# A change to a kernel

A Trainium2 kernel in raw Bass. Each change is traced through the code before it is run; then its result is given, and at the end why.

## The inputs

From the reference program:

~~~python
D_MODEL = 1024
BATCH = 1
SEQ = 256
DEPTH = 2
N_MIXERS = 2
CONV_WIDTH = 3
ATTN_GROUPS = ((128, 1), (512, 4), (2048, 16))
N_GROUPS = len(ATTN_GROUPS)
HEADS_PER_GROUP = 5
HEAD_DIM = 64
ATTN_WIDTH = N_GROUPS * HEADS_PER_GROUP * HEAD_DIM
ROPE_THETA = 10000.0
D_FF = 2816
N_EXPERTS = 8
TOP_K = 2
D_FF_EXPERT = 2816
RMS_EPS = 1e-6
N_EVEN = (DEPTH + 1) // 2
N_ODD = DEPTH // 2
CTX_LEN = 256
GRID_W = 64
N_EVEN_2 = (DEPTH + 1) // 2
N_ODD_2 = DEPTH // 2
EPS = 1e-6
ML_HEADS = 4
ML_DQK = 128
ML_DV = 128
ML_CHUNK = 64
ML_QK_W = ML_HEADS * ML_DQK
ML_W = ML_HEADS * ML_DV
ML_GATES = 4 * ML_HEADS
GLA_HEADS = 4
GLA_DK = 64
GLA_DV = 128
GLA_LR = 16
GLA_TAU = 16.0
GLA_CHUNK = 32
GLA_QK_W = GLA_HEADS * GLA_DK
GLA_W = GLA_HEADS * GLA_DV
MIX_W = ML_W + GLA_W
IN_SIZES = (ML_QK_W, ML_QK_W, ML_W, ML_W, ML_GATES, GLA_QK_W, GLA_QK_W, GLA_W, GLA_W, 2 * GLA_LR)
IN_WIDTH = sum(IN_SIZES)
RW_HEAD = 64
RW_HEADS = D_MODEL // RW_HEAD
RW_DECAY_LR = 64
RW_A_LR = 64
def setup_inputs(seed=0):
    out = dict(first_inputs(seed))
    for name, value in second_inputs(seed + 1).items():
        if name != "x":
            out[name + "_2"] = value
    return out
def setup_inputs(seed=0):
    import zlib
    import numpy as np
    out = dict(_drawn_inputs(seed))
    spreads = {}
    factors = {'ffn_conv_b_2': 6.811,
     'ev_conv_b_2': 33.261,
     'ev_gla_b_2': 4.989,
     'ev_head_g_2': 64.0,
     'rw_w1_2': 8.0,
     'rw_w2_2': 8.0,
     'rw_a0_2': 4.938,
     'rw_a1_2': 5.036,
     'rw_a2_2': 4.935}
    for name, (base, spread) in spreads.items():
        noise = np.random.default_rng([zlib.crc32(name.encode()), seed]).standard_normal(out[name].shape)
        drawn = base * np.exp(spread * noise) if base else spread * noise
        out[name] = jnp.asarray(drawn.astype(out[name].dtype))
    for name, factor in factors.items():
        out[name] = (out[name] * factor).astype(out[name].dtype)
    return out
~~~

## The kernel

This version passes the check below. Parts that the changes do not touch are left out, as marked.

~~~python
import numpy as np
import concourse.bass as bass
from concourse import mybir
F32 = mybir.dt.float32
I32 = mybir.dt.int32
U32 = mybir.dt.uint32
ALU = mybir.AluOpType
ACT = mybir.ActivationFunctionType
AX = mybir.AxisListType
P = 128
D = 1024
KD = D // P
S = 256
T = 2 * S
F = 2816
KF = F // P
# ... lines 17 to 23 left out
LAT = slice(S, T)
CTX = slice(0, S)
GRID_W = 64
CH = 64
# ... lines 28 to 34 left out
    at, out = 0, {}
# ... lines 36 to 42 left out
U_UP, U_DOWN = 22, 11
# ... lines 44 to 46 left out
WIDE = 512
class Signal:
    def __init__(self, nc, name):
        self.sem = nc.alloc_semaphore(name)
        self.base = 0
    def at(self, n):
        return self.base + n
class Share:
    def __init__(self, sem, base):
        self.sem, self.base = sem, base
    def at(self, n):
        return self.base + n
class Link:
    def __init__(self, signal, eng):
        self.s, self.eng, self.n, self.turn, self.per = signal, eng, 0, None, 0
# ... lines 62 to 81 left out
class Kernel:
    def __init__(self, nc, aps):
# ... lines 84 to 86 left out
        self.X = sb("X", [P, KD, T])
        self.H = sb("H", [P, KD, T])
        self.W = sb("W", [P, 16384])
# ... lines 90 to 95 left out
        self.ps = nc.alloc_psum_tensor("ps", [P, 8, 512], F32)
# ... lines 97 to 102 left out
        self.hat = sb("hat", [P, 4, P])
# ... lines 104 to 128 left out
    def shared(self, name, n):
        if name not in self.by_name:
            self.by_name[name] = Signal(self.nc, name)
        s = self.by_name[name]
        s.base += n
        return Share(s.sem, s.base - n)
# ... lines 135 to 149 left out
def parts_of_pairs(unit):
    q, end = 4 * unit, 4 * unit + 4
    while q < end:
        pair, at = divmod(q, KF // 2)
        n = min(end - q, KF // 2 - at)
        yield pair, at, n, q % 4, at + n == KF // 2
        q += n
class Plan:
    def __init__(self, owner, more=0, seven=0, early=0, first=1, paired=None):
        self.product, self.paired = {}, paired
# ... lines 160 to 188 left out
        self.total = n
    def at(self, u):
        return self.place[0, u]
    def beside(self, u):
        i, last = self.place[0, u] + 1, len(self.order)
        while i < last and self.order[i][0] == 1:
            yield i, self.order[i][1]
            i += 1
# ... lines 197 to 199 left out
def refill(k, sp, unit_done, n_units, turn=None, per=0, total_units=None, ahead=None, first=0):
# ... lines 201 to 210 left out
def gemm(k, pe, n_out, kt, rhs, out, before, signals, first=0, turn=None, rounds=0, plan=None, ada=None, ready=None,
         abreast=1, shared_bank=False, more=None):
# ... lines 213 to 216 left out
        at = u if plan is None else plan.at(u)
# ... lines 218 to 233 left out
class Modulation:
    def __init__(self, k, groups, c, width, bank, done=None):
        self.k, self.groups, self.c, self.width, self.bank = k, groups, c, width, bank
        self.done = done or k.mm
        self.units = groups * KD // 4
        self.at = 7 if width == 1 else 22
        part = self.at + 32
        first = 0 if width == 1 else 312
        self.spread = k.spread[:, first:first + KD * part].rearrange("p (k n) -> p k n", k=KD)
# ... lines 243 to 256 left out
class Several:
    def __init__(self, *each):
        self.each = each
        self.units = sum(m.units for m in each)
        self.done = each[0].done if each else None
# ... lines 262 to 266 left out
class Filling:
    def __init__(self, k, ada, place):
        self.k, self.ada, self.place, self.given = k, ada, place, 0
        self.done, self.base = ada.done, ada.done.base
        self.done.base += ada.units
# ... lines 272 to 281 left out
    def wait(self, eng, n=None):
        eng.wait_ge(self.done.sem, self.base + (self.ada.units if n is None else n))
def stage_start(k, ada, rms):
# ... lines 285 to 287 left out
    with nc.Block() as block:
        @block.sync
        def _(sp):
# ... lines 291 to 294 left out
            sp.dma_start(k.X[:, :, LAT], k.a["tokens"][:, :, LAT]).then_inc(k.dma.sem, 16)
# ... lines 296 to 304 left out
        def _(pe):
# ... lines 306 to 311 stand in the diff
            act.activation(k.cs[:, :], k.vec[:, VEC["c"].start:VEC["c2"].stop], ACT.Silu).then_inc(k.act.sem, 1)
            act.wait_ge(k.dma.sem, 48)
            for o in range(KD):
                rms.square(act, o, k.X[:, o, LAT])
# ... lines 316 to 330 left out
class Finish:
    def __init__(self, k, ada, rows, tail, bank=5):
        self.k, self.ada, self.rows, self.tail, self.bank = k, ada, rows, tail, bank
        self.copied, self.turned, self.taken = (k.shared("modulation_" + n, 1) for n in ("copied", "turned", "taken"))
        self.n = ada.width * ada.groups
# ... lines 336 to 346 left out
    def vector(self, dve):
        k = self.k
        link = Link(k.dvel, dve)
        dve.wait_ge(self.turned.sem, self.turned.at(1))
        self.tail(dve, link, k.ps[:, self.bank, 0:4 * self.n].rearrange("p (s o h) -> p o s h", s=4, h=self.ada.width))
        link.close()
        dve.sem_inc(self.taken.sem, 1)
# ... lines 354 to 388 left out
def ada1(k, bank, groups=6, done=None):
    return Modulation(k, groups, 0, 1, bank, done)
def ada2(k, bank, done=None):
    return Modulation(k, 12, 8, 2, bank, done)
class Rms:
    COLUMNS, SPREAD = 4, 5
    def __init__(self, k, name, blocks, at, squares=KD):
        self.k, self.blocks = k, blocks
        self.squares = k.shared(f"{name}_squares", squares)
        self.sums, self.mean, self.root, self.inverse, self.spread = (
            k.shared(f"{name}_{n}", 1) for n in ("sums", "mean", "root", "inverse", "spread"))
        self.own = slice(min(blocks), max(blocks) + 1)
        self.r = k.sm[:, at:at + NB]
        self.first = True
    def add_up(self, pe, x, blocks):
        for n, b in enumerate(blocks):
            mm = pe.matmul(self.k.ps[:, self.COLUMNS, b:b + 1], lhsT=x[:, n * P:(n + 1) * P], rhs=self.k.ones[:, 0:1],
                           start=self.first, stop=True, skip_group_check=True)
            self.first = False
        return mm
    def invert(self, dve):
        own = self.own
        dve.wait_ge(self.sums.sem, self.sums.at(1))
# ... lines 412 to 427 left out
class ContextSums:
    def __init__(self, k):
        self.k = k
        self.tiles = [k.W[:, 12288 + S * i:12288 + S * (i + 1)] for i in range(KD)]
        self.squares, self.added = (k.shared(f"context_{n}", c) for n, c in (("squares", KD), ("added", KD - 1)))
    def scalar(self, act):
        for i in range(KD):
            act.activation(self.tiles[i], self.k.X[:, i, CTX], ACT.Square).then_inc(self.squares.sem, 1)
    def pool(self, pool):
        for i in range(1, KD):
            pool.wait_ge(self.squares.sem, self.squares.at(i + 1))
            if i > 1:
                pool.wait_ge(self.added.sem, self.added.at(i - 1))
            pool.tensor_tensor(self.tiles[0], self.tiles[0], self.tiles[i], ALU.add).then_inc(self.added.sem, 1)
    def tensor(self, pe, rms):
# ... lines 443 to 451 stand in the diff
        if o >= 2:
# ... lines 453 to 467 stand in the diff
    def __init__(self, k, sq, total):
        super().__init__(k, LAT, sq, total)
        self.own = slice(0, NB)
        self.kept = k.sm[:, 420:422]
# ... lines 472 to 477 left out
class EarlyContext:
    def __init__(self, k, scale, shift):
        self.k, self.scale, self.shift = k, scale, shift
        self.tiles = [k.const[:, 3 * P + i * S:3 * P + (i + 1) * S] for i in range(KD - 1)] + [k.reset[:, 0:S]]
        self.normed, self.copied = k.shared("context_normed", KD), k.shared("context_copied", KD)
    def spread(k):
        return k.ps[:, 3, 0:S]
    def vector(self, dve):
        k = self.k
        for i in range(KD):
            dve.tensor_tensor(self.tiles[i], k.X[:, i, CTX], EarlyContext.spread(k), ALU.mult).then_inc(self.normed.sem, 1)
# ... lines 489 to 495 left out
class Ahead(Beside):
    SUMS = 7
    def __init__(self, k, cols, sq, total, xy, yy):
        super().__init__(k, cols, sq, total)
        n = cols.stop - cols.start
        self.cols, self.n = cols, n
        self.crossed, self.cross_sums = k.shared("crossed", 4), k.shared("cross_sums", 1)
        self.xy, self.yy = [x[:, 0:n] for x in xy], [x[:, 0:n] for x in yy]
        self.first_cross = True
    def cross(self, dve, link, o, Y):
        y = Y[:, o, 0:self.n]
        at = 2 if o == 0 else o % 2
# ... lines 508 to 533 left out
    def add_totals(self, pe):
        pe.wait_ge(self.added.sem, self.added.at(KD - 2))
        self.add_up(pe, self.total, self.blocks)
        pe.wait_ge(self.crossed.sem, self.crossed.at(2))
        self.cross_up(pe, self.xy[2], 0)
        self.cross_up(pe, self.yy[2], NB)
    def add_last(self, pe):
        pe.wait_ge(self.squares.sem, self.squares.at(KD))
        self.add_up(pe, self.sq[1], self.blocks).then_inc(self.sums.sem, 1)
        pe.wait_ge(self.crossed.sem, self.crossed.at(3))
        self.cross_up(pe, self.xy[1], 0)
        pe.wait_ge(self.crossed.sem, self.crossed.at(4))
        self.cross_up(pe, self.yy[1], NB).then_inc(self.cross_sums.sem, 1)
class Weighed(Ahead):
    SQUARES = 4
    def __init__(self, k, cols, sq, xy):
        Rms.__init__(self, k, "beside", range(cols.start // P, cols.stop // P), 400)
        self.cols, self.n = cols, cols.stop - cols.start
        self.sq, self.xy = [x[:, 0:self.n] for x in sq], [x[:, 0:self.n] for x in xy]
        self.crossed, self.cross_sums = k.shared("crossed", 2), k.shared("cross_sums", 1)
        self.first_cross = True
        self.weighed, self.weights = k.shared("weighed", KD - 1), k.shared("weights_known", 1)
        self.two = k.sm[:, 424:440].rearrange("p (o n) -> p o n", n=2)
        self.first_weighed = True
# ... lines 558 to 561 left out
    def square(self, act, o, src):
        if o >= self.SQUARES:
            act.wait_ge(self.weighed.sem, self.weighed.at(o - self.SQUARES + 1))
        act.activation(self.sq[o % self.SQUARES], src, ACT.Square).then_inc(self.squares.sem, 1)
    def add_up_weighed(self, pe, o):
        if o == 0:
            pe.wait_ge(self.weights.sem, self.weights.at(1))
        pe.wait_ge(self.squares.sem, self.squares.at(o + 1))
# ... lines 570 to 573 left out
        mm.then_inc(self.weighed.sem if o < KD - 1 else self.sums.sem, 1)
# ... lines 575 to 579 left out
        at = 2 if o == 0 else o % 2
# ... lines 581 to 591 left out
    def add_totals(self, pe):
        pe.wait_ge(self.crossed.sem, self.crossed.at(1))
        self.cross_up(pe, self.xy[2], 0)
    def add_last(self, pe):
        self.add_up_weighed(pe, KD - 1)
        pe.wait_ge(self.crossed.sem, self.crossed.at(2))
        self.cross_up(pe, self.xy[1], 0).then_inc(self.cross_sums.sem, 1)
class Norm:
    def __init__(self, k, cols, scale, shift, rms):
        self.k, self.cols, self.scale, self.shift, self.rms = k, cols, scale, shift, rms
# ... lines 602 to 608 stand in the diff
        self.rms.invert(dve)
        for i in range(KD):
            dve.tensor_tensor(k.H[:, i, cols], k.X[:, i, cols], k.ps[:, Rms.SPREAD, cols], ALU.mult).then_inc(self.normed.sem, 1)
# ... lines 612 to 621 left out
class AfterY(Norm):
    PARTS, BY_POOL, OWN = (0, 1, 3, 2, 5, 4, 7, 6), (3, 5, 7), (0, 1, 2, 4, 6)
    def __init__(self, k, cols, scale, shift, before, Y):
        super().__init__(k, cols, scale, shift, Rms(k, "after", range(cols.start // P, cols.stop // P), 404, squares=0))
        self.rms.SPREAD = 7
        self.before, self.Y, self.n = before, Y, cols.stop - cols.start
        self.part, self.changed, self.odd = k.shared("part", KD), k.shared("changed", KD - 3), k.shared("odd_changed", 3)
        self.sums_of_x, self.tail = k.sm[:, 408:412], k.sm[:, 412:416]
# ... lines 630 to 633 left out
    def vector(self, dve, then=lambda i: None, later=0):
        k, cols, Y, before, rms = self.k, self.cols, self.Y, self.before, self.rms
# ... lines 636 to 638 left out
        dve.wait_ge(before.sums.sem, before.sums.at(1))
# ... lines 640 to 655 left out
        def change(i):
            dve.wait_ge(self.part.sem, self.part.at(self.PARTS.index(i) + 1))
            dve.tensor_tensor(k.X[:, i, cols], k.X[:, i, cols], Y[:, i, 0:self.n], ALU.add).then_inc(self.changed.sem, 1)
        def scaled(i):
# ... lines 660 to 663 left out
            dve.tensor_tensor(k.H[:, i, cols], k.X[:, i, cols], k.ps[:, rms.SPREAD, cols], ALU.mult).then_inc(self.normed.sem, 1)
# ... lines 665 to 681 left out
        k, cols = self.k, self.cols
# ... lines 683 to 695 left out
class AfterFirst(Norm):
    def __init__(self, k, early, scale, shift, pairs, g):
        super().__init__(k, LAT, scale, shift, Rms(k, "after", range(NB), 404, squares=2 * KD))
        self.early = early
        self.g, self.pairs = g, pairs
        self.paired, self.first_spread, self.changed = k.shared("paired", 1), k.shared("first_spread", 1), k.shared("changed", KD)
        self.before = k.sm[:, 400:404]
        self.six, self.context, self.part = k.sm[:, 402:408], k.sm[:, 420:422], k.sm[:, 416:418]
        self.sums_of_x = k.sm[:, 408:412]
    def tensor(self, pe, beside):
        k, rms = self.k, self.rms
# ... lines 707 to 712 left out
        rms.blocks = (2, 3)
# ... lines 714 to 721 left out
    def vector(self, dve):
        k, rms, part = self.k, self.rms, self.part
# ... lines 724 to 726 left out
        total = self.pairs[0]
# ... lines 728 to 754 left out
    def scalar(self, act):
        k, rms = self.k, self.rms
        for i in range(KD):
            act.activation(self.pairs[i][:, 0:S], k.X[:, i, LAT], ACT.Square).then_inc(rms.squares.sem, 1)
            act.activation(self.pairs[i][:, S:2 * S], k.X[:, i, LAT], ACT.Square, scale=self.g(i)).then_inc(rms.squares.sem, 1)
# ... lines 760 to 767 left out
def norm1(k, i, rms):
    m = k.mod1
    return Norm(k, LAT, lambda t, h: m[:, i, 8 + t:9 + t], lambda t, h: m[:, i, t:t + 1], rms)
# ... lines 771 to 773 left out
class Gate:
    def __init__(self, k, layer, which, cols):
        self.k, self.layer, self.which, self.cols = k, layer, which, cols
        self.g = k.sm[:, 0:16].rearrange("p (t h) -> p t h", h=2)
        self.known = k.shared("gate_known", 1)
        self.halves = [(h, c) for h, c in enumerate((CTX, LAT)) if c.start >= cols.start and c.stop <= cols.stop]
    def vector(self, dve):
        v = 3 * self.which + 2
        dve.tensor_tensor(self.g, self.k.mod2[:, self.layer, v * 8:v * 8 + 8, :],
                          self.k.v("norm_g2", self.layer * 32 + (2 * self.which + 1) * 8, 8).unsqueeze(2).to_broadcast([P, 8, 2]),
                          ALU.mult).then_inc(self.known.sem, 1)
# ... lines 785 to 790 left out
def stage_last(k, Y, rms):
    scaled, out_ready, stored = k.shared("part", KD), k.shared("changed", KD), k.dma
    with k.nc.Block() as block:
        @block.sync
        def _(sp):
            for i in range(KD):
                sp.wait_ge(out_ready.sem, out_ready.at(i + 1))
                sp.dma_start(k.a["out"][:, i, :], k.X[:, i, LAT]).then_inc(stored.sem, 16)
# ... lines 799 to 805 stand in the diff
            rms.take_root(act)
        @block.vector
        def _(dve):
            rms.invert(dve)
            for i in range(KD + 1):
                if i < KD:
                    dve.tensor_tensor(Y[:, i, 0:S], Y[:, i, 0:S], k.ps[:, Rms.SPREAD, LAT], ALU.mult).then_inc(scaled.sem, 1)
                if i:
                    dve.wait_ge(scaled.sem, scaled.at(i))
                    dve.tensor_tensor(k.X[:, i - 1, LAT], k.X[:, i - 1, LAT], Y[:, i - 1, 0:S], ALU.add).then_inc(out_ready.sem, 1)
CONV_ORDER = [o for i in range(8) for o in (16 + i, 8 + i)] + list(range(8))
def stage_conv_in(k, ada, pre):
# ... lines 818 to 822 left out
    unit_done, out_done, signals, total = p.unit_done, p.out_done, p.signals, p.total
# ... lines 824 to 838 left out
    with nc.Block() as block:
        @block.sync
        def _(sp):
            refill(k, sp, unit_done, 12)
            sp.dma_start(k.X[:, :, CTX], k.a["tokens"][:, :, CTX]).then_inc(k.dma.sem, 16)
# ... lines 844 to 846 left out
        def _(pe):
# ... lines 848 to 852 left out
            def sums_done(u):
                pe.wait_ge(k.dve.sem, k.dve.at(done["S4", u] if u > 1 else done["T4", 0]))
# ... lines 855 to 871 left out
        def _(dve):
# ... lines 873 to 878 left out
            def outputs(u):
                dve.wait_ge(k.act.sem, k.act.at(done["first", u]))
                dve.wait_ge(k.dve.sem, k.dve.at(done["C12", u]))
# ... lines 882 to 910 left out
def stage_out_residual(k, x, gate, rms, finishes, context=None):
    nc = k.nc
    unit_done, out_done, signals, total = plan([i // KD for i in range(8 * KD)])
    with nc.Block() as block:
# ... lines 915 to 918 left out
        def _(pe):
            def before(o):
# ... lines 921 to 923 left out
                    pe.wait_ge(k.dve.sem, k.dve.at(o - 3))
# ... lines 925 to 930 stand in the diff
                if o % 2 == 0 and o // 2 < len(finishes):
                    finishes[o // 2].vector(dve)
                dve.wait_ge(k.mm.sem, k.mm.at(out_done[o]))
                dve.scalar_tensor_tensor(k.X[:, o, LAT], k.ps[:, o % 4, 0:S], gate(o), k.X[:, o, LAT],
                                         ALU.mult, ALU.add).then_inc(k.dve.sem, 1)
        @block.scalar
        def _(act):
            if context:
                context.scalar(act)
            for finish in finishes:
                finish.scalar(act)
            for o in range(8):
                act.wait_ge(k.dve.sem, k.dve.at(o + 1))
                rms.square(act, o, k.X[:, o, LAT])
# ... lines 945 to 952 left out
class Seven:
    P1, P6, P7, P5, P2, P4, P3 = range(1, 8)
    FIRST, SEVENTH, FIFTH, SIXTH = 0, 1, 2, 3
    def __init__(self, k, plan, B, n, at, done):
# ... lines 957 to 959 left out
        free = [at]
# ... lines 961 to 963 left out
        self.T = [None] + [take(4 * h).rearrange("p (k t) -> p k t", k=4) for _ in range(4)]
        self.S = [take(4 * WIDE).rearrange("p (s n) -> p s n", s=4) for _ in range(2)]
# ... lines 966 to 969 left out
    def quarter(self, u):
        w = self.k.ring[:, self.k.slot(self.plan.at(u)), :]
        return lambda a, b: w[:, WIDE * (2 * a + b - 3):WIDE * (2 * a + b - 2)]
# ... lines 973 to 977 left out
        k, S, T, B, done = self.k, self.S[u % 2], self.T, self.B, self.done
        A = self.quarter(u)
# ... lines 980 to 985 left out
        after = lambda name, u: pe.wait_ge(k.dve.sem, k.dve.at(done[name, u]))
# ... lines 987 to 1005 left out
        k, T, B, done = self.k, self.T, self.B, self.done
# ... lines 1007 to 1012 left out
    def sums(self, dve, u):
        k, S, done = self.k, self.S[u % 2], self.done
        A = self.quarter(u)
# ... lines 1016 to 1023 left out
        dve.wait_ge(k.dve.sem, k.dve.at(done["S2", u]))
# ... lines 1025 to 1036 left out
    def late(self, dve, u):
        k, h = self.k, self.h
        self.product_done(dve, u, self.P4)
# ... lines 1040 to 1045 stand in the diff
    def __init__(self, k, plan, A, T, sums, x1, u2, u3, v, c, banks, done):
        self.k, self.plan, self.A, self.h, self.done = k, plan, A, S // 2, done
        self.T1, self.T2, self.T4 = (T[n * self.K2:(n + 1) * self.K2] for n in range(3))
        self.sums_at, self.x1, self.u2, self.u3, self.v, self.c, self.banks = sums, x1, u2, u3, v, c, banks
    def B(self, a, b):
        return lambda kk: self.A[:, (a - 1) * self.K2 + kk, (b - 1) * self.h:b * self.h]
    def quarter(self, u):
        return super().quarter(self.plan.paired + u)
# ... lines 1054 to 1061 left out
        eng.wait_ge(self.k.mm.sem, self.k.mm.at(self.plan.product["pair", pair] + n))
    def unit_over(self, eng, u):
        eng.wait_ge(self.k.mm.sem, self.k.mm.at(self.plan.unit_done[self.plan.at(self.plan.paired + u)]))
    def products(self, pe, u, bank_free, after=lambda pair, n: None):
        k, A = self.k, self.quarter(u)
        S2, S3, S4 = self.sums_at[u % 2]
        self.landed(pe, u)
        for pair, first, n, q, ends in parts_of_pairs(u):
# ... lines 1070 to 1103 left out
        k, kk, A, h = self.k, f % self.K2, self.A, self.h
# ... lines 1105 to 1113 left out
    def token_sums_order(f):
        kk = f % Paired.K2
# ... lines 1116 to 1134 stand in the diff
        dve.tensor_tensor(S4, A(1, 2), S2, ALU.subtract).then_inc(k.dve.sem, 1)
    LOWER = ("U2", "U3", "V", "C22", "C21")
# ... lines 1137 to 1157 left out
def stage_swiglu(k, i, ada, pre, rms, finish):
# ... lines 1159 to 1162 left out
    unit_done, out_done, signals, total = p.unit_done, p.out_done, p.signals, p.total
    A = k.W[:, 0:KF * S].rearrange("p (o t) -> p o t", o=KF)
    sil = k.W[:, KF * S:(KF + 2) * S].rearrange("p (o t) -> p o t", o=2)
    n_units, last = U_DOWN, KD // 2 - 1
# ... lines 1167 to 1172 left out
    for u in range(1, KF):
        for where, name, v in [(below, *x) for x in Paired.token_sums_order(u - 2)] * (u > 1) + \
                [(done, name, u) for name in ("U2", "U3", "C22")] + [(done, "A", u - 1)] * (u > 1) + \
                ([(done, s, u + 1) for s in ("S1", "S3", "S2", "S4")] if u + 1 < KF else [(below, s, 0) for s in Paired.SUMS]) + \
                [(done, "C21", u), (done, "C12", u)]:
            n += 1
            where[name, v] = n
        done["x1", u], done["half", u - 1], done["first", u] = 3 * u - 2, 3 * u - 1, 3 * u
    done["x1", 1], done["half", 0] = 2, 1
# ... lines 1182 to 1194 stand in the diff
    acts = done["half", KF - 1] = 3 * KF - 2
    below.update({("first", pair): acts + pair + 1 for pair in range(last + 1)})
    dves = n + len(by_dve)
# ... lines 1198 to 1200 left out
    paired = Paired(k, p, A, pieces, [[seven.S[b][:, m, :] for m in range(3)] for b in range(2)],
                    seven.x1[0], seven.u2[0], seven.u3[0], seven.x1[1], seven.up, (5, 4, 7, 0, 1, 3, 2), below)
    with nc.Block() as block:
# ... lines 1204 to 1207 left out
        def _(pe):
# ... lines 1209 to 1213 left out
            def sums_done(u):
                pe.wait_ge(k.dve.sem, k.dve.at(done["S4", u] if u > 1 else done["T4", 0]))
# ... lines 1216 to 1219 left out
            def bank_free(pair, n):
                if pair:
                    paired.bank_read(pe, pair - 1, n)
                elif n == paired.P5:
                    pe.wait_ge(k.act.sem, k.act.at(done["first", KF - 1]))
                elif n == paired.P4:
                    pe.wait_ge(k.dve.sem, k.dve.at(done["C21", KF - 1]))
                elif n == paired.P3:
                    pe.wait_ge(k.dve.sem, k.dve.at(done["C12", KF - 1]))
            for u in range(n_units):
                if u == n_units - 1:
                    finish.tensor(pe)
# ... lines 1232 to 1237 stand in the diff
            h = S // 2
            def second_half(u):
                act.wait_ge(k.dve.sem, k.dve.at(done["C12", u]))
# ... lines 1241 to 1249 left out
                    act.wait_ge(k.dve.sem, k.dve.at(done["A", u - 2]))
# ... lines 1251 to 1264 left out
        def _(dve):
# ... lines 1266 to 1281 left out
            for u in range(1, KF):
# ... lines 1283 to 1287 left out
                if u + 1 < KF:
                    seven.sums(dve, u + 1)
                else:
                    paired.sums(dve, 0)
# ... lines 1292 to 1295 left out
            paired.sums(dve, 1)
            def update(o, cols, src):
# ... lines 1298 to 1310 stand in the diff
                    paired.lower(dve, pair, lower)
# ... lines 1312 to 1314 left out
                    if pair < last:
                        paired.second_half(dve, pair, upper[:, h:S])
                        paired.made(dve, "C12", pair)
                        update(a, whole, upper)
                    else:
                        paired.made(dve, "C11", pair)
                        update(a, slice(0, h), upper[:, 0:h])
                        update(a, slice(h, S), paired.v)
# ... lines 1323 to 1328 stand in the diff
    k.unit += len(p.order)
def stage_attention(k, pre, ada):
    nc = k.nc
    W = k.W
    q = W[:, 0:8 * S].rearrange("p (o t) -> p o t", o=8)
    kT = W[:, 16 * S:24 * S].rearrange("p (o t) -> p o t", o=8)
    V = W[:, 24 * S:24 * S + 2 * D].rearrange("p (b d) -> p b d", b=2)
# ... lines 1336 to 1343 left out
    unit_done, out_done, signals, total = plan(owner)
# ... lines 1345 to 1435 left out
    sums = k.sm[:, 32:62]
# ... lines 1437 to 1559 left out
class Moe:
    def __init__(self, k):
        W = k.W
        self.Ht = W[:, 0:2048].rearrange("p (b d) -> p b d", b=2)
        self.A = W[:, 2048:10496].rearrange("p (f r n) -> p f r n", f=KF, r=3)
# ... lines 1565 to 1568 left out
        free = k.H[:, :, :].rearrange("p k t -> p (k t)")
# ... lines 1570 to 1708 left out
    def __init__(self, k, moe, turn, mm, act, dve, weights, landed):
        self.k, self.moe, self.turn = k, moe, turn
        self.mm, self.act, self.dve = mm, act, dve
        self.weights, self.landed = weights, landed
        W = k.W
        self.A = W[:, 2048:4864].rearrange("p (f n) -> p f n", f=KF)
        self.Hg = W[:, 4864:5888].rearrange("p (k n) -> p k n", k=KD)
        self.Y = W[:, 5888:6912]
        self.pick = W[:, 6912:7168].rearrange("p (b n) -> p b n", b=2)
        self.gated = W[:, 7168:7424].rearrange("p (b n) -> p b n", b=2)
        self.back = W[:, 7424:7680]
        self.G = W[:, 7680:8192].rearrange("p (i f) -> p i f", i=2)
# ... lines 1721 to 1727 left out
        ps = k.ps
# ... lines 1729 to 1820 left out
    ps = k.ps
# ... lines 1822 to 1824 left out
    sem = {n: k.shared("moe_" + n, 0) for n in (
        "picked", "gated", "gathered", "hg", "up", "silu", "g", "turned", "a", "backs", "back", "down",
        "y_act", "y_dve", "given", "x")}
    wait = lambda eng, name, n: eng.wait_ge(sem[name].sem, n)
# ... lines 1829 to 2021 left out
class SecondSlots:
    def __init__(self, k, moe, gate, unit0):
        self.k, self.moe, self.gate, self.unit0 = k, moe, gate, unit0
        self.uses = [len(range(s, EXPERT_UNITS, 4)) for s in range(4)]
        self.side = k.W[:, 8192:16384].rearrange("p (s n) -> p s n", s=4)
# ... lines 2027 to 2031 left out
    def turns(self, eng, body, last=lambda: None):
# ... lines 2033 to 2047 left out
        self.turns(sp, body, last=lambda: sp.sem_inc(k.turns_over, 1))
# ... lines 2049 to 2052 left out
    def vector(self, dve):
        self.turns(dve, lambda t: self.slot(t).vector(
            dve, dve.value_load(self.moe.over[0:1, bass.ds(t, 1)], min_val=0, max_val=2 * NE - 1), self.gate))
class Square:
    def __init__(self, k, cols, Y, gate, rms):
        self.k, self.cols, self.Y, self.gate, self.rms = k, cols, Y, gate, rms
        self.n = cols.stop - cols.start
        self.unit_done, self.out_done, self.signals, self.total = plan([i // KD for i in range(8 * KD)])
    def vector(self, dve):
        k = self.k
        link = Link(k.dvel, dve)
        for o in range(KD - 1):
            dve.wait_ge(k.act.sem, k.act.at(o + 1))
            self.rms.cross(dve, link, o, self.Y)
        link.close()
# ... lines 2068 to 2078 left out
def stage_last_ffn(k, Y, pre, rms):
    nc = k.nc
    layer, cols, n = 1, LAT, S
    A = k.W[:, 0:KF * n].rearrange("p (o t) -> p o t", o=KF)
# ... lines 2083 to 2085 left out
    unit_done, out_done, signals, total = p.unit_done, p.out_done, p.signals, p.total
    down0, n_units, last = 2 * KF, U_DOWN, KD // 2 - 1
    gate = Gate(k, layer, 1, cols)
    by_dve = []
    for f in range(KF + 1):
        if f < KF:
# ... lines 2092 to 2106 stand in the diff
    done = {x: m + 1 for by in (by_dve, by_act) for m, x in enumerate(by)}
    free = lambda at, m: k.W[:, 5632 + at:5632 + at + m]
    sums = [[free(1536 * b + WIDE * m, WIDE) for m in range(3)] for b in range(2)]
    pieces = [free(3584 + m * P, P) for m in range(16)] + [k.H[:, o, half * P:(half + 1) * P] for o in range(KD) for half in range(2)]
    pieces.append(k.const[:, 3 * P:4 * P])
    paired = Paired(k, p, A, pieces, sums, *(free(3072 + m * P, P) for m in range(4)), None, (4, 5, 6, 7, 0, 1, 2), done)
# ... lines 2113 to 2117 left out
    with nc.Block() as block:
# ... lines 2119 to 2122 left out
        def _(pe):
# ... lines 2124 to 2130 left out
            def bank_free(pair, name):
                if pair:
                    paired.bank_read(pe, pair - 1, name)
                elif name in (paired.P4, paired.P2, paired.P3):
                    f = KF - 1 if name == paired.P3 else KF - 2
# ... lines 2136 to 2141 stand in the diff
            gate.vector(dve)
            link = Link(k.dvel, dve)
            for f in range(KF):
# ... lines 2145 to 2156 left out
                        ins.then_inc(k.dve.sem, 1)
# ... lines 2158 to 2176 stand in the diff
                        paired.second_half(dve, pair, upper[:, n // 2:n])
        @block.gpsimd
# ... lines 2179 to 2197 left out
class Halved(Seven):
    def __init__(self, k, plan, done, T, sums, x1, u2, u3, banks, sixth):
        self.k, self.plan, self.h, self.done = k, plan, S, done
        self.T = [None, *T]
        self.S2, self.S3, self.S4 = sums
        self.x1, self.u2, self.u3 = x1, u2, u3
        self.BANKS, self.SIXTH = banks, sixth
# ... lines 2205 to 2221 left out
        k, T = self.k, self.T
        A = self.quarter(u)
# ... lines 2224 to 2242 left out
        k, T = self.k, self.T
# ... lines 2244 to 2252 left out
        k, A = self.k, self.quarter(u)
# ... lines 2254 to 2257 left out
        A = self.quarter(u)
# ... lines 2259 to 2288 left out
class Turned(Halved):
    def __init__(self, k, halved, first, products, unit, homes):
        super().__init__(k, None, halved.done, halved.T[1:], homes[0:3], *homes[3:6], halved.BANKS, halved.SIXTH)
        self.h, self.firstu, self.unit = T, first, unit
        self.product_at = lambda u: products + 7 * (u - first)
    def units(self, u):
        return [self.unit + 2 * (u - self.firstu) + n for n in range(2)]
    def quarter(self, u):
        k = self.k
        w = [k.ring[:, k.slot(n), :] for n in self.units(u)]
        return lambda a, b: w[a - 1][:, (b - 1) * 4 * S:b * 4 * S]
# ... lines 2300 to 2327 left out
def stage_both_ffn(k, Y, ada, pre, rms, finish):
    nc = k.nc
    layer, cols = 0, slice(0, T)
    A = k.W[:, 0:KF * T].rearrange("p (o t) -> p o t", o=KF)
# ... lines 2332 to 2334 left out
    unit_done, out_done, signals, total = p.unit_done, p.out_done, p.signals, p.total
# ... lines 2336 to 2339 left out
    by_dve = [("S3", 1), ("S1", 1), ("S2", 1), ("S4", 1), ("T1", 0), ("T2", 0), ("T4", 0), ("T3", 0)]
# ... lines 2341 to 2354 left out
    B = lambda a, b: k.H[:, 4 * a - 4:4 * a, S * b - S:S * b]
    token_sum = lambda at: k.W[:, at:at + 4 * S].rearrange("p (k t) -> p k t", k=4)
    levels, hat = k.const[:, 3 * P:17 * P], k.hat[:, :, :].rearrange("p a b -> p (a b)")
# ... lines 2358 to 2500 left out
        W = k.W
# ... lines 2502 to 2510 left out
        self.ends = k.sm[:, 128:134].rearrange("p (j n) -> p j n", j=2)
        self.ss, self.rstd = k.sm[:, 160:192], k.sm[:, 192:224]
        self.r = [k.sm[:, 224 + 4 * i:228 + 4 * i] for i in range(2)]
        free = lambda i: W[:, 10240 + i * T:10240 + (i + 1) * T]
        self.rows, self.w2, self.I, self.F, self.e, self.B = (self.gate[:, i, :] for i in range(6))
        self.L = [[free(0), free(1)], [free(2), free(3)]]
def stage_even_project(k, ev, pre, slots):
# ... lines 2518 to 2522 left out
    unit_done, out_done, signals, total = p.unit_done, p.out_done, p.signals, p.total
# ... lines 2524 to 2527 left out
    ps = k.ps
    conv = range(1, 9)
    R = slice(0, 48)
    sem = {n: nc.alloc_semaphore("even_" + n) for n in (
        "w2_in", "rows", "picked", "apart", "la", "abs", "exp", "ln", "conv", "gates", "decays", "turned", "turned_out",
        "dve")}
    B = lambda a, b: k.H[:, 4 * a - 4:4 * a, S * b - S:S * b]
    values = range(un, un + 2)
    by_dve = [(x, u0) for x in ("S3", "S1", "S2", "S4")] + [(x, 0) for x in ("T1", "T2", "T3", "T4")]
# ... lines 2537 to 2558 left out
        blocks = slice(2 * half, 2 * half + 2)
# ... lines 2560 to 2814 left out
class Mix:
    READY = U_SQ
    def __init__(self, k):
        slots = [k.ring[:, k.slot(u), :] for u in range(self.READY, RING)]
        H = k.H[:, :, :].rearrange("p o t -> p (o t)")
# ... lines 2820 to 2824 left out
        self.A = [slots[3][:, 0:1280], slots[4][:, 0:1280]]
        self.Q = [slots[3][:, 1280 + i * 256:1536 + i * 256] for i in range(2)]
        self.mask = slots[3][:, 1792:2048].rearrange("p (z t) -> p z t", z=2)
        self.sq = slots[4][:, 1280:1792]
# ... lines 2829 to 2838 left out
    ps = k.ps
    mx = Mix(k)
    steps = [(j, l, z) for j in range(2) for l in range(8, -1, -1) for z in range(2)]
# ... lines 2842 to 3311 left out
def halves_of(x):
    return [x[:, 0:T], x[:, T:2 * T]]
def block2_even(k, slots, early):
# ... lines 3315 to 3318 left out
    Y = k.W[:, 11264:15360].rearrange("p (o t) -> p o t", o=KD)
# ... lines 3320 to 3334 left out
def stage_rwkv_project(k, pre):
# ... lines 3336 to 3349 left out
    B = lambda u: (lambda a, b: XB[mix(u) % 2][:, 4 * a - 4:4 * a, S * b - S:S * b])
# ... lines 3351 to 3537 left out
class Scan:
    TILES = 8
    SA, U, Y = (3, 4), (5, 6), 7
# ... lines 3541 to 4218 left out
def block2_rwkv(k, pre):
    stage_rwkv_project(k, pre)
    Y = k.W[:, 11264:15360].rearrange("p (o t) -> p o t", o=KD)
    free = halves_of(k.W[:, 15360:16384])
    quarters = [k.W[:, i * T:i * T + S] for i in range(7)]
# ... lines 4224 to 4237 stand in the diff
    x = stage_conv_in(k, second, norm1(k, 0, rms))
# ... lines 4239 to 4245 stand in the diff
    finishes = [finish1(k, fourth, 3, k.W[:, 0:WIDE]), finish2(k, fifth, 0, k.W[:, WIDE:2 * WIDE])]
    context = ContextSums(k)
    stage_out_residual(k, k.H[:, :, LAT], gate(2), rms, finishes, context)
    moe = Moe(k)
    stage_router(k, moe, norm1(k, 3, rms))
# ... lines 4251 to 4392 left out
def kernel(**inputs):
# ... lines 4394 to 4398 left out
    aps = {n: nc.dram_tensor(n, a.shape, mybir.dt.from_np(a.dtype), kind="ExternalInput").ap() for n, a in arrays.items()}
    aps["out"] = nc.dram_tensor("out", (P, KD, S), F32, kind="ExternalOutput").ap()
# ... lines 4401 to 4404 left out
~~~

## The check

Each version is built for the chip and then run in the instruction-level simulator with its race detector on. The run must end, and the outputs must be finite and agree with the reference within bounds. A version can fail by a data race, a semaphore race, a deadlock, NaN or inf, wrong values, a read of memory that it has not written, or a refusal by the build. The simulator fills memory that was never written with NaN and refuses most reads of bytes that still belong to an earlier tile.

## Change 1, to the kernel above

~~~diff
--- before.py
+++ after.py
@@ -306,6 +306,7 @@
             pe.wait_ge(k.dvel.sem, 3)
             for v in range(ada.units):
                 ada.unit(pe, v, v)
+            rms.add_totals(pe)
         @block.scalar
         def _(act):
             act.wait_ge(vec_in.sem, 16)
@@ -443,9 +444,9 @@
         pe.wait_ge(self.added.sem, self.added.at(KD - 1))
         rms.add_up(pe, self.tiles[0], (0, 1))
 class Beside(Rms):
-    def __init__(self, k, cols, sq, total):
+    def __init__(self, k, cols, sq, total, by_pool=KD - 2):
         super().__init__(k, "beside", range(cols.start // P, cols.stop // P), 400)
-        self.added = k.shared("beside_added", KD - 2)
+        self.by_pool, self.added = by_pool, k.shared("beside_added", by_pool)
         n = cols.stop - cols.start
         self.sq, self.total = [x[:, 0:n] for x in sq], total[:, 0:n]
     def square(self, act, o, src):
@@ -453,15 +454,19 @@
             act.wait_ge(self.added.sem, self.added.at(max(1, o - 2)))
         act.activation(self.sq[o % 2], src, ACT.Square).then_inc(self.squares.sem, 1)
     def add(self, pool):
-        for o in range(1, KD - 1):
+        for o in range(1, self.by_pool + 1):
             pool.wait_ge(self.squares.sem, self.squares.at(o + 1))
             if o > 1:
                 pool.wait_ge(self.added.sem, self.added.at(o - 1))
             pool.tensor_tensor(self.total, self.sq[0] if o == 1 else self.total, self.sq[o % 2], ALU.add)\
                 .then_inc(self.added.sem, 1)
-    def add_tiles(self, pe):
-        pe.wait_ge(self.added.sem, self.added.at(KD - 2))
+    def add_totals(self, pe):
+        pe.wait_ge(self.added.sem, self.added.at(self.by_pool))
+        pe.wait_ge(self.squares.sem, self.squares.at(KD - 1))
         self.add_up(pe, self.total, self.blocks)
+        for o in range(self.by_pool + 1, KD - 1):
+            self.add_up(pe, self.sq[o % 2], self.blocks)
+    def add_last(self, pe):
         pe.wait_ge(self.squares.sem, self.squares.at(KD))
         self.add_up(pe, self.sq[1], self.blocks).then_inc(self.sums.sem, 1)
 class WithContext(Beside):
@@ -602,7 +607,7 @@
         self.halves = [(h, c) for h, c in enumerate((CTX, LAT)) if c.start >= cols.start and c.stop <= cols.stop]
         self.normed, self.h = k.shared("normed", KD), k.shared("input_ready", KD)
     def tensor(self, pe):
-        self.rms.add_tiles(pe)
+        self.rms.add_last(pe)
         self.rms.to_all(pe)
     def vector(self, dve):
         k, cols = self.k, self.cols
@@ -799,7 +804,7 @@
             sp.wait_ge(stored.sem, stored.at(16 * KD))
         @block.tensor
         def _(pe):
-            rms.add_tiles(pe)
+            rms.add_last(pe)
             rms.to_all(pe)
         @block.scalar
         def _(act):
@@ -925,6 +930,7 @@
                 if o == 7 and context:
                     context.tensor(pe, rms)
             gemm(k, pe, 8, KD, lambda kk: x[:, kk, :], lambda o: k.ps[:, o % 4, 0:S], before, signals)
+            rms.add_totals(pe)
         @block.vector
         def _(dve):
             for o in range(8):
@@ -1040,6 +1046,11 @@
         dve.tensor_tensor(self.bottom(u)[:, 0:h], self.bank(self.SEVENTH), self.u2[u % 2], ALU.add).then_inc(k.dve.sem, 1)
         self.product_done(dve, u, self.P3)
         dve.tensor_tensor(self.top(u), self.bank(self.FIFTH), self.u2[u % 2], ALU.add).then_inc(k.dve.sem, 1)
+def order_of_pairs():
+    for u in range(U_DOWN):
+        ends = [(pair, n) for pair, _first, n, _q, ends in parts_of_pairs(u) if ends]
+        steps = [("sums", u + 1)] * (1 < u + 1 < U_DOWN) + [("join", pair) for pair, _n in ends]
+        yield u, steps[::-1] if ends and ends[0][1] == 1 else steps
 class Paired(Seven):
     P1, P6, P7, P5, P4, P2, P3 = range(1, 8)
     K2 = KF // 2
@@ -1116,19 +1127,13 @@
         return [("T1", kk)] if f < Paired.K2 else [("T2", kk), ("T3", kk), ("T4", kk)]
     SUMS = ("S3", "S1", "S2", "S4")
     def sums(self, dve, u):
-        self.sums_of_outputs(dve, u)
-        self.other_sums(dve, u)
-    def sums_of_outputs(self, dve, u):
         k, A = self.k, self.quarter(u)
-        _S2, S3, _S4 = self.sums_at[u % 2]
+        S2, S3, S4 = self.sums_at[u % 2]
         self.landed(dve, u)
         if u >= 2:
             self.unit_over(dve, u - 2)
         dve.tensor_tensor(S3, A(1, 1), A(2, 1), ALU.subtract).then_inc(k.dve.sem, 1)
         dve.tensor_tensor(A(2, 1), A(2, 1), A(2, 2), ALU.add).then_inc(k.dve.sem, 1)
-    def other_sums(self, dve, u):
-        k, A = self.k, self.quarter(u)
-        S2, _S3, S4 = self.sums_at[u % 2]
         self.made(dve, "S1", u)
         dve.tensor_tensor(S2, A(2, 1), A(1, 1), ALU.subtract).then_inc(k.dve.sem, 1)
         self.made(dve, "S2", u)
@@ -1182,13 +1187,14 @@
     done["C21", 0] = done["C12", 0] = done["A", 0]
     done["first", 0] = 1
     by_dve = Paired.token_sums_order(KF - 2) + [("A", KF - 1)] + Paired.token_sums_order(KF - 1) + [(x, 1) for x in Paired.SUMS]
-    for u in range(n_units):
-        if 1 < u + 1 < n_units:
-            by_dve += [(x, u + 1) for x in Paired.SUMS]
-        for pair, _first, _n, _q, ends in parts_of_pairs(u):
-            if ends:
-                by_dve += [(x, pair) for x in Paired.LOWER] + [("X", 2 * pair + 1), ("C11", pair)]
-                by_dve += [("C12", pair), ("X", 2 * pair)] if pair < last else [("X11", pair), ("XV", pair), ("X", 2 * pair)]
+    for _u, steps in order_of_pairs():
+        for step, n_step in steps:
+            if step == "sums":
+                by_dve += [(x, n_step) for x in Paired.SUMS]
+                continue
+            pair = n_step
+            by_dve += [(x, pair) for x in Paired.LOWER] + [("X", 2 * pair + 1), ("C11", pair)]
+            by_dve += [("C12", pair), ("X", 2 * pair)] if pair < last else [("X11", pair), ("XV", pair), ("X", 2 * pair)]
     below.update({x: n + m + 1 for m, x in enumerate(by_dve)})
     done["A", KF - 1] = below["A", KF - 1]
     below.update({("A", f): done["A", f] for f in range(KF)})
@@ -1232,6 +1238,7 @@
                 paired.products(pe, u, bank_free)
                 for place, v in p.beside(KF + u):
                     ada.unit(pe, place, v)
+            rms.add_totals(pe)
         @block.scalar
         def _(act):
             pre.scalar(act)
@@ -1298,13 +1305,10 @@
                 x = k.X[:, o, LAT][:, cols]
                 dve.scalar_tensor_tensor(x, src, m[:, i, 16 + o:17 + o], x, ALU.mult, ALU.add).then_inc(k.dve.sem, 1)
             h, whole = S // 2, slice(0, S)
-            for u in range(n_units):
-                if 1 < u + 1 < n_units:
-                    paired.sums(dve, u + 1)
-                if u == n_units - 2:
-                    finish.vector(dve)
-                for pair, _first, _n, _q, ends in parts_of_pairs(u):
-                    if not ends:
+            for u, steps in order_of_pairs():
+                for step, pair in steps:
+                    if step == "sums":
+                        paired.sums(dve, pair)
                         continue
                     a, b = 2 * pair, 2 * pair + 1
                     upper, lower = paired.c
@@ -1323,6 +1327,8 @@
                         paired.product_done(dve, pair, paired.P3)
                         paired.made(dve, "XV", pair)
                         update(a, slice(h, S), paired.of(paired.P3))
+                if u == n_units - 2:
+                    finish.vector(dve)
     k.mm.base += total
     k.act.base += acts + last + 1
     k.dve.base += dves
@@ -2092,15 +2098,11 @@
             by_dve.append(("conv", f))
         if f > 0:
             by_dve += [("A", f - 1)] + Paired.token_sums_order(f - 1)
-        if f in (KF - 2, KF - 1):
-            by_dve += [(x, 0) for x in Paired.SUMS[2 * (f - KF + 2):2 * (f - KF + 3)]]
-    by_dve += [(x, 1) for x in Paired.SUMS]
-    for u in range(n_units):
-        if 1 < u + 1 < n_units:
-            by_dve += [(x, u + 1) for x in Paired.SUMS]
-        for pair, _first, _n, _q, ends in parts_of_pairs(u):
-            if ends:
-                by_dve += [(x, pair) for x in (*Paired.LOWER, "C11", "C12")]
+        if f >= KF - 2 and f < KF:
+            by_dve += [(x, f - KF + 2) for x in Paired.SUMS]
+    for _u, steps in order_of_pairs():
+        for step, x_step in steps:
+            by_dve += [(x, x_step) for x in (Paired.SUMS if step == "sums" else (*Paired.LOWER, "C11", "C12"))]
     by_act = [("gelu", f) for f in range(KF)]
     for pair in range(last + 1):
         by_act += [("first", pair), ("Y", 2 * pair + 1), ("Y", 2 * pair)]
@@ -2136,6 +2138,7 @@
                     paired.made(pe, "conv" if name != paired.P2 else "A", f)
             for u in range(n_units):
                 paired.products(pe, u, bank_free)
+            rms.add_totals(pe)
         @block.vector
         def _(dve):
             pre.vector(dve)
@@ -2158,19 +2161,16 @@
                 if f > 0:
                     up(dve, f - 1)
                     paired.token_sums(dve, f - 1)
-                if f == KF - 2:
-                    paired.sums_of_outputs(dve, 0)
-                elif f == KF - 1:
-                    paired.other_sums(dve, 0)
+                if f >= KF - 2:
+                    paired.sums(dve, f - KF + 2)
             up(dve, KF - 1)
             link.close()
             paired.token_sums(dve, KF - 1)
-            paired.sums(dve, 1)
-            for u in range(n_units):
-                if 1 < u + 1 < n_units:
-                    paired.sums(dve, u + 1)
-                for pair, _first, _n, _q, ends in parts_of_pairs(u):
-                    if ends:
+            for _u, steps in order_of_pairs():
+                for step, pair in steps:
+                    if step == "sums":
+                        paired.sums(dve, pair)
+                    else:
                         upper, lower = Y[:, 2 * pair, 0:n], Y[:, 2 * pair + 1, 0:n]
                         paired.lower(dve, pair, lower)
                         paired.first_half(dve, pair, upper[:, 0:n // 2])
@@ -4224,14 +4224,14 @@
     rms = Weighed(k, LAT, quarters[0:4], quarters[4:7])
     stage_rwkv(k, Square(k, LAT, Y, Gate(k, 1, 0, LAT), rms))
     pre = AfterY(k, LAT, *parts2(k, 1, 1), rms, Y)
-    rms = Beside(k, LAT, free, k.hat[:, :, :].rearrange("p a b -> p (a b)"))
+    rms = Beside(k, LAT, free, k.hat[:, :, :].rearrange("p a b -> p (a b)"), by_pool=KD - 3)
     stage_last_ffn(k, Y, pre, rms)
     stage_last(k, Y, rms)
 def block1(k):
     gate = lambda i: (lambda o: k.mod1[:, i, 16 + o:17 + o])
     first, second, third, fourth = ada1(k, 6, 4), ada1(k, 6, 8), ada1(k, 6), ada1(k, 7, done=k.between)
     fifth = ada2(k, 6, done=k.between)
-    beside = lambda at: Beside(k, LAT, halves_of(k.W[:, at:at + 2 * T]), k.W[:, at + 2 * T:at + 3 * T])
+    beside = lambda at, by_pool=KD - 2: Beside(k, LAT, halves_of(k.W[:, at:at + 2 * T]), k.W[:, at + 2 * T:at + 3 * T], by_pool)
     rms = beside(10240)
     stage_start(k, first, rms)
     finish_alone(k, finish1(k, first, 0, k.W[:, 0:WIDE]))
@@ -4239,7 +4239,7 @@
     finish = finish1(k, second, 1, k.W[:, 0:WIDE], late=0)
     rms = beside(10240)
     stage_out_residual(k, x, gate(0), rms, [finish])
-    pre, rms = norm1(k, 1, rms), beside(6144)
+    pre, rms = norm1(k, 1, rms), beside(6144, KD - 3)
     stage_swiglu(k, 1, third, pre, rms, finish1(k, third, 2, k.W[:, 15360:15360 + WIDE], bank=6))
     stage_attention(k, norm1(k, 2, rms), Several(fourth, fifth))
     rms = WithContext(k, halves_of(k.W[:, 10240:10240 + 2 * T]), k.W[:, 10240 + 2 * T:10240 + 3 * T])
~~~

### Trace

1. Hunks in order.
 - `stage_start`: PE gains `rms.add_totals(pe)` after the modulation units. It touches PSUM bank 4 (`COLUMNS`) and `k.ones`.
 - `Beside`: `by_pool` sizes `beside_added`. `add` stops at `by_pool`. `add_tiles` splits into `add_totals` and `add_last`.
 - `Norm.tensor` and `stage_last`: `add_last` replaces `add_tiles`.
 - `stage_out_residual`: `add_totals` after the gemm.
 - New `order_of_pairs`. `Paired.sums` merges its two halves.
 - `stage_swiglu`: `by_dve` and the DVE loop use the new order, `finish.vector` moves, PE gains `add_totals`.
 - `stage_last_ffn`: the sums of units 0 and 1 fall at f = 20 and 21, the same new order is used, PE gains `add_totals`.
 - The callers pass `KD - 3` in two places.

2. Does the two-slot ring of squares still hold? `square` waits `self.added.at(max(1, o - 2))` for o >= 2. At o=2 it waits 1, and add 1 has read sq[0] and sq[1]. At o=4 it waits 2 (add 2 read sq[0]). At o=7 it waits 5 (add 5 read sq[1]). With `by_pool` = 5 the pool performs adds 1..5, so the largest wait, 5, is reached. Square 6 stays in sq[0] and square 7 goes to sq[1], so nothing overwrites square 6.

3. Does PE then sum all eight squares? With 5 pool adds, total holds squares 0..5. `range(6, 7)` adds sq[0], which is square 6. `add_last` adds sq[1], square 7. With 6, total holds 0..6 and `range(7, 7)` is empty. The wait `squares.at(KD - 1)` = 7 covers square 6. The `beside_added` base grows by the same `by_pool` that the pool increments, so later shares line up. `Ahead` takes the default 6, which its own `added.at(KD - 2)` matches.

4. Accumulation flags. For blocks (2, 3) the first matmul has `start=True`, which clears the bank's bits, and column 3 then overwrites. Later matmuls into those columns add. The Trainium skill's PSUM page states exactly this rule for a matmul without first_mm. With context, columns 0 and 1 come first with the start, at o == 7, and columns 2 and 3 find clear bits and overwrite. The sum now stays open across a block end, so another start in bank 4 would break it. `finish_alone` uses bank 5 and the modulations use 6 and 7. The first PE lines of the following stages are left out, but every product there needs H, which needs the spread that follows `add_last`.

5. Bank 4 in `stage_swiglu`. The bank tuple is (5, 4, 7, 0, 1, 3, 2) and P6 is index 2, so P6 sits in bank 4. Can the new start hit the last pair's P6 before it is read? `add_totals` waits for seven squares. The updates run X1, X0, ..., X7, X6, so seven squares need at least one of X7 and X6. Both follow LOWER of pair 3, which begins with U2; by Winograd's scheme U2 is P1+P6. The remaining joins use P2, P3 or SBUF values. The chain DVE to ACT square to PE orders the read before the write.

6. Bank 4 in `stage_last_ffn`. The tuple (4, 5, 6, 7, 0, 1, 2) puts P1 in bank 4. A DVE instruction takes at most one PSUM tensor input, so P1 reaches U2 through an SBUF copy, which fits ("first", pair) and `x1`. LOWER of pair 3 follows that copy, and the seventh square follows LOWER. A C11 that reread P1 from PSUM would also need P2 in SBUF, and no buffer for that is visible. The body of `first_half` is left out.

7. `order_of_pairs` by hand. Quarters are 4 per unit and 11 per pair. Pair 0 ends in u=2 with n=3, pair 1 in u=5 with n=2, pair 2 in u=8 with n=1, pair 3 in u=10 with n=4. Only u=8 is reversed: join 2, then sums 9. Does this deadlock? Join 2 waits for products of pair 2, whose last quarter is the first part of unit 8. That part needs sums 8, issued at u=7. PE's later parts of unit 8 wait for the banks that join 2 frees, and sums 9 waits only for unit 7. No cycle. The counts come from the same generator as the instructions, so the numbers agree. At u=9 the only step is sums 10, and `finish.vector` follows it as before.

8. Sums in `stage_last_ffn`. The list gives f=20: conv 20, A 19, token sums 19, SUMS 0, and f=21: conv 21, A 20, token sums 20, SUMS 1. Then come A 21 and its token sums. The DVE loop issues the same sequence. SUMS 1 writes W[7168:8704], earlier than before. Could an up-phase temporary live there? W[5632:11264] is assigned to sums, x pieces and token pieces, but the temporaries' lines (2145 to 2156) are left out. Unit 1's weights wait on the ring; conv 21 has already waited on PE work far along, so the slot should be free.

9. Is any user of the removed split missed? `stage_both_ffn` gains no `add_totals`. The second block normalises the branch output before adding it, so its successor is an `AfterY`, which takes an `Ahead` with its own `add_totals` and `add_last`. That rms was able to answer `add_totals` before the change. Its construction is left out. `Weighed` defines both methods.

10. `stage_start`: are the operands ready? ACT issues all eight squares in this block and waits for `added` up to 5, so the pool adds run there. `k.ones` is now read two blocks earlier. Its writer is left out; a DMA among the 48 counted, or a pool memset before the adds, would be ordered through squares or added.

11. `stage_out_residual`: banks 0 to 3 carry outputs and 5 the finishes, so bank 4 is free. The final PE wait needs seven updates, whose matmuls were all issued earlier on PE. No cycle arises.

12. Weighing. No printed line yields a fault. The riskiest new access is the start into bank 4 while P6 or P1 of the last pair lay there; `pe.wait_ge(self.squares.sem, self.squares.at(KD - 1))` closes it. What remains is unseen: the temporaries beside SUMS 1, and the writer of `ones`. The forecast is that the version passes; a data race would be the next likeliest result.

Verdict before the run: it passes the check (chance of passing: 75 in 100).

### Result

The version passed the check. It also gave the right result on a Trainium2 chip.

## Why change 1 passed

A near version failed with a data race:

~~~text
PsumBankConflict: PSUM bank conflict (core 0): PE WRITE(ps) and the earlier DVE READ(ps) both use PSUM bank 4, partitions 0-31, and nothing orders them: the earlier instruction is DVE instruction #506 and engine PE is only synchronized with DVE instructions through #502.
Prior Instruction I-3715 : DVE TensorTensor wait:S[act_done]>=91 out=[dt.float32@W_set+14080:[[16384, 128], [1, 128]]] in=[dt.float32@ps_set+2048:[[4096, 128], [1, 128]], dt.float32@W_set+13824:[[16384, 128], [1, 128]]] op=AluOpType.add  update:S[dve_done]++1
[cut]
~~~

From that version to this one:

~~~diff
--- before.py
+++ after.py
@@ -463,7 +463,7 @@
     def add_totals(self, pe):
         pe.wait_ge(self.added.sem, self.added.at(self.by_pool))
+        pe.wait_ge(self.squares.sem, self.squares.at(KD - 1))
         self.add_up(pe, self.total, self.blocks)
         for o in range(self.by_pool + 1, KD - 1):
-            pe.wait_ge(self.squares.sem, self.squares.at(o + 1))
             self.add_up(pe, self.sq[o % 2], self.blocks)
     def add_last(self, pe):
~~~

`stage_swiglu` and `stage_last_ffn` now use `by_pool` = `KD - 3` = 5. In `stage_swiglu`, P6 sits in bank 4, the bank of `COLUMNS`. `rms.add_totals(pe)` opens the sum there, and without a long enough wait the last pair may still be unread.

The deciding rule is the PSUM bank page's: PE and DVE must not use one bank and quadrant at once. The message enforces the same rule.

`added.at(5)` implies only `squares.at(6)`, because pool add o waits `squares.at(o + 1)`. Six squares can come from pairs 0 to 2 alone. The passing line `pe.wait_ge(self.squares.sem, self.squares.at(KD - 1))` asks for seven, so at least one of X6 and X7 is squared. Both follow `LOWER` of pair 3, where bank 4 is read.

The near version kept the squares wait inside the loop, after `self.add_up(pe, self.total, self.blocks)`. Its message shows a PE write to bank 4 that reaches DVE only through #502, while #506 reads `ps_set+2048`, which is 4 × 512, bank 4. The add of a PSUM and an SBUF operand after an `act_done` wait fits U2 = P1 + P6 of pair 3. The message does not name the matmul or the stage; `total`'s first matmul in `stage_swiglu` is likely. With `by_pool` = 6, `added` already implies seven squares.

The trace in hindsight. Step 5 decided it: its chain from seven squares back to `LOWER` is what the near version breaks, and step 12 names the very line.

One false detail, in step 7: "sums 9 waits only for unit 7". The code also has `self.landed(dve, u)` and `made` for S1 and S2. No cycle follows from them in the printed code.

The unit and pair counts recount correctly (ends n = 3, 2, 1, 4).

Steps 4, 5, 6, 8, 9 and 10 lean on left-out lines: the next stages' first PE work, the body of `lower`, the body of `first_half`, the temporaries beside SUMS 1, the rms after `stage_both_ffn`, and the writer of `ones`. The pass settles these for the simulator, and the right result on the chip agrees for that run.

To carry over. When a PSUM accumulation is started earlier and fewer pool adds precede it, recount how many updates the wait before the first matmul implies. Check that they reach past the last read of whatever product shares that bank.
